# A change to a kernel

A Trainium2 kernel in raw Bass. Each change is traced through the code before it is run; then its result is given, and at the end why.

## The inputs

From the reference program:

~~~python
D_MODEL = 1024
BATCH = 1
SEQ = 1024
DEPTH = 2
DEC_BATCH = 1
DEC_SEQ = 64
PAST_LEN = 256
CHUNK = 64
QBLOCK = 128
ROPE_THETA = 500000.0
EPS = 1e-6
HEAD_DIM = 64
ROT_DIM = HEAD_DIM // 4
A_HEADS = 8
A_KV_HEADS = 2
IDX_HEADS = 8
IDX_DIM = 32
IDX_ROT = IDX_DIM // 4
TOPK_MAX = 256
B_HEADS = 8
Q_RANK = 256
KV_RANK = 128
B_NOPE = 64
B_ROPE = 32
B_VDIM = 64
C_HEADS = 8
D_HEADS = 8
D_FF = 2816
CONV_W = 3
N_EVEN = (DEPTH + 1) // 2
N_ODD = DEPTH // 2
EVEN_SPLIT = [A_HEADS * HEAD_DIM, A_KV_HEADS * HEAD_DIM, A_KV_HEADS * HEAD_DIM,
              IDX_HEADS * IDX_DIM, IDX_DIM, IDX_HEADS, Q_RANK, KV_RANK, B_ROPE]
ODD_SPLIT = [C_HEADS * HEAD_DIM] * 3 + [C_HEADS] + [D_HEADS * HEAD_DIM] * 3
EVEN_IN = sum(EVEN_SPLIT)
ODD_IN = sum(ODD_SPLIT)
EVEN_MIX = A_HEADS * HEAD_DIM + B_HEADS * B_VDIM
ODD_MIX = (C_HEADS + D_HEADS) * HEAD_DIM
kernel_name = 'hybrid_dsa_mla_fox_stickbreak_convffn_step'
~~~

The reference program's inputs, by name, type and shape:

~~~text
x_prompt: float32 [1, 1024, 1024]
x_sample: float32 [1, 64, 1024]
cache_a_k: float32 [1, 1, 256, 2, 64]
cache_a_v: float32 [1, 1, 256, 2, 64]
cache_a_idx_k: float32 [1, 1, 256, 32]
cache_b_latent: float32 [1, 1, 256, 128]
cache_b_rope: float32 [1, 1, 256, 32]
cache_c_k: float32 [1, 1, 256, 8, 64]
cache_c_v: float32 [1, 1, 256, 8, 64]
cache_c_logf: float32 [1, 1, 256, 8]
cache_d_k: float32 [1, 1, 256, 8, 64]
cache_d_v: float32 [1, 1, 256, 8, 64]
state_ffn_conv: float32 [2, 1, 2, 2816]
g_mix: float32 [2, 1024]
g_ffn: float32 [2, 1024]
g_final: float32 [1024]
w_in_even: float32 [1, 1024, 1480]
g_b_q: float32 [1, 256]
g_b_kv: float32 [1, 128]
w_b_uq: float32 [1, 256, 768]
w_b_ukv: float32 [1, 128, 1024]
w_o_even: float32 [1, 1024, 1024]
w_in_odd: float32 [1, 1024, 3080]
b_forget: float32 [1, 8]
w_o_odd: float32 [1, 1024, 1024]
w_up: float32 [2, 1024, 5632]
w_conv: float32 [2, 3, 2816]
b_conv: float32 [2, 2816]
w_down: float32 [2, 2816, 1024]
~~~

## The kernel

This version passes the check below. Parts that the changes do not touch are left out, as marked.

~~~python
import math
from contextlib import ExitStack
import concourse.bass as bass
from concourse import mybir
F32 = mybir.dt.float32
F32R = mybir.dt.float32r
BF16 = mybir.dt.bfloat16
ALU = mybir.AluOpType
ACT = mybir.ActivationFunctionType
AX_X = mybir.AxisListType.X
ds = bass.ds
P = 128
D = 1024
KD = D // P
SEQ, DEC, PAST = 1024, 64, 256
NT = SEQ // P
TOK = SEQ + DEC
# ... lines 18 to 22 left out
A_IN, C_IN, D_IN = 1480, 1544, 1536
# ... lines 24 to 26 left out
NF = FF // P
NEG = -1.0e30
GONE = -3.4e38
ROPE_COLS = 2 * (8 + 4 + 16)
RA, RI, RB = 0, 16, 24
FROM = 1
class Phase:
    free = []
    last = []
# ... lines 36 to 41 left out
        Phase.last = self.sems
        return self.ctx.__exit__(*a)
    def sb(self, name, shape, dt=F32):
        return self.ctx.enter_context(self.nc.sbuf_tensor(f"{self.name}_{name}", shape, dt))
    def twin(self, name, shape):
        return twin(self.nc, self.ctx, f"{self.name}_{name}", shape)
    def ps(self, name, shape=(P, 512), dt=F32):
        return self.ctx.enter_context(self.nc.psum_tensor(f"{self.name}_{name}", list(shape), dt))
    def sem(self, name):
        self.sems.append(Phase.free.pop(0))
        return self.sems[-1]
# ... lines 53 to 76 left out
        Phase.last = []
        return self.ctx.enter_context(self.nc.Block())
    @staticmethod
    def provide(nc, ctx):
        Phase.free = [ctx.enter_context(nc.semaphore(f"stage_sem{j}")) for j in range(SEMAPHORES)]
        shared = {x: ctx.enter_context(nc.semaphore(x)) for x in SHARED}
        Phase.unset, Phase.last = Phase.free + list(shared.values()), []
        return shared
SEMAPHORES = 84
# ... lines 86 to 105 left out
def is_last(i):
    return isinstance(i, int) and i == NT
# ... lines 108 to 114 left out
class Norm:
    def __init__(self, ph, nc, consts, x, g_dram):
        self.nc, self.x = nc, x
        self.ident = consts["ident"]
        self.g_dram = g_dram
# ... lines 120 to 146 left out
    def dve_norm(self, dve, i):
# ... lines 148 to 153 left out
        v.tensor_scalar(self.hn[0:n, :], self.x(i)[0:n], self.stat[0:n, 2:3], None, ALU.mult).then_inc(self.hn_ready, 1)
# ... lines 155 to 162 left out
    def dve_scale_g(self, dve, i, lo, n=P):
        if isinstance(i, int) and i == 0:
            dve.wait_ge(self.g_in, FROM + 16)
        for b in range(2):
            dve.wait_ge(self.ht_ready, FROM + i * 2 + b + 1)
            self.nc.vector.tensor_tensor(lo[b], self.tp[b][:].rearrange("p (k t) -> p k t", k=4)[:, :, 0:n],
                                         bc(self.gT[:, 4 * b:4 * b + 4], n), ALU.mult).then_inc(self.hf_ready, 1)
    def act_hi(self, act, i, hi, lo):
        for b in range(2):
            act.wait_ge(self.hf_ready, FROM + i * 2 + b + 1)
            self.nc.scalar.activation(hi[b], lo[b], ACT.Copy).then_inc(self.hi_ready, 1)
    def dve_lo(self, dve, i, hi, lo, lo_r):
        for b in range(2):
            dve.wait_ge(self.hi_ready, FROM + i * 2 + b + 1)
            self.nc.vector.tensor_tensor(lo_r[b], lo[b], hi[b].bitcast(F32), ALU.subtract).then_inc(self.lo_ready, 1)
def three_passes(nc, out, lhs, rhs, first, last, on_top=False):
# ... lines 179 to 188 left out
        nc.tensor.matmul(bank, one, one.unsqueeze(1).to_broadcast([P, 4, P]), start=True, stop=True)
FAR = KD - 1
def twin(nc, ctx, name, shape, side="left"):
    raw = ctx.enter_context(nc.sbuf_tensor(name, shape, F32, side=side))
    at = nc.sbuf_top if side == "right" else nc.sbuf_base - 4 * math.prod(shape[1:])
    return raw, nc.alloc_sbuf_tensor_at(f"{name}_r", shape, F32R, offset=at)
class Ahead:
    def __init__(self, shared, name, w_dram, homes, low, late=(), pairs=False, x=None):
        self.w_dram, self.homes, self.low, self.late, self.pairs, self.x = w_dram, homes, low, late, pairs, x
        self.soon = [k for k in range(FAR) if k not in late]
        self.order = self.soon + list(late) + [FAR]
# ... lines 200 to 205 left out
    def fetch(self, sp, k, home, sem):
        for p, r in self.rows_of(k):
            sp.dma_start(home[p], self.w_dram[r]).then_inc(sem, 16)
    def count(self, ks):
        return 16 * sum(len(self.rows_of(k)) for k in ks)
    def fetch_soon(self, sp):
        for k in self.soon:
            self.fetch(sp, k, self.homes[k], self.soon_in)
    def fetch_late(self, sp):
        for k in self.late:
            self.fetch(sp, k, self.homes[k], self.late_in)
    def wait(self, eng, k):
        if k in self.late:
# ... lines 219 to 225 stand in the diff
    gw = [494, 494, 492] if even else [386] * 4 if fox else [512] * 3
    go = [sum(gw[:g]) for g in range(ng)]
    order = list(range(KD)) if pre is None else pre.order
    ident = consts["ident"]
    with Phase(nc, f"proj_{kind}") as ph:
        sb, sem = ph.sb, ph.sem
        whi = sb("whi", [P, KD, width], F32R)
        wraw, wlo = ph.twin("wlo", [P, KD if pre is None else KD - FAR, width])
        raw_of, low_of = [[w[:, k, :] for k in range(KD if pre is None else KD - FAR)] for w in (wraw, wlo)]
        if pre is not None:
            raw_of, low_of = pre.homes + raw_of, pre.low + low_of
        x = sb("x", [P, D]) if pre is None else pre.x
# ... lines 238 to 243 left out
            return parts(hhi[slot], 0, span(i)[0])
        def rest_of(i, slot):
            return parts(hraw[slot], 0, span(i)[0])
# ... lines 247 to 253 stand in the diff
        w_in = [sem(f"w_in{j}") for j in range(2 * ng if pre is None else 1)]
        w_hi, w_lo = sem("w_hi"), sem("w_lo")
        x_in, trig_in = sem("x_in"), sem("trig_in")
# ... lines 257 to 263 left out
            patterns = sb("patterns", [P, 3, P])
            ident_in, patterns_in, eps_set, spread = sem("ident_in"), sem("patterns_in"), sem("eps_set"), sem("spread")
        dve_rope, zeroed, rr_done = sem("dve_rope"), sem("zeroed"), sem("rr_done")
# ... lines 267 to 282 stand in the diff
            cqT_ready, qb_mm, qb_cp, qbT_ready, gq_in, qbT_stored = (
                sem("cqT_ready"), sem("qb_mm"), sem("qb_cp"), sem("qbT_ready"), sem("gq_in"),
                sem("qbT_stored"))
# ... lines 286 to 292 left out
        def _(sp):
            def load_w():
                if pre is not None:
                    pre.fetch(sp, FAR, raw_of[FAR], w_in[0])
                    return
                for g in range(ng):
# ... lines 299 to 301 left out
                    for k in range(KD):
                        c = slice(go[g], go[g] + gw[g])
                        sp.dma_start(raw_of[k][:, c], w_dram[k * P:(k + 1) * P, c]).then_inc(w_in[2 * g + k // 4], 16)
            def load(i):
                if not is_first(i):
                    sp.wait_ge(norm.hn_ready, FROM + i)
                if is_last(i):
                    sp.dma_start(x[0:DEC, :], x_src[1]).then_inc(x_in, 16)
                else:
                    sp.dma_start(x[:], rows(x_src[0], i * P, P)).then_inc(x_in, 16)
            def store(i):
                n, pre, r0 = (DEC, "s", 0) if is_last(i) else (P, "p", i * P)
                def put(name, src):
                    sp.dma_start(rows(out[f"{pre}_{name}"], r0, n), src).then_inc(stored, 16)
                if not even:
                    sp.wait_ge(proj_act, FROM + ng * i + ng)
                    put(f"{kind}_k", proj[0:n, 512:1024])
                    put(f"{kind}_v", proj[0:n, 1024:1536])
                    return
                sp.wait_ge(post, FROM + i + 1)
                put("a_k", proj[0:n, 512:640])
                put("a_v", proj[0:n, 640:768])
# ... lines 324 to 329 stand in the diff
            def load_cache():
                def put(home, name):
                    rows = dram[name][0, 0]
                    rows = rows.rearrange("(b p) g d -> p b (g d)", p=P) if len(rows.shape) == 3 else rows.rearrange("(b p) d -> p b d", p=P)
                    sp.dma_start(home, rows).then_inc(cache_in, 16)
                if even:
# ... lines 336 to 339 left out
                    put(dst["v"][:, NT:NT + 2, :], "cache_a_v")
                else:
                    put(rows4.rearrange("p b c n -> p b (c n)"), f"cache_{kind}_k")
                    put(dst["v"][:, NT:NT + 2, :], f"cache_{kind}_v")
            if pre is None:
                load(0)
                sp.dma_start(ident[:], dram["patterns"][0]).then_inc(ident_in, 16)
# ... lines 347 to 350 left out
            if fox:
                sp.dma_start(dst["bf"][:], dram["b_forget"][0:1, :].to_broadcast([P, 8])).then_inc(few_in, 16)
                sp.dma_start(dst["past"][:], dram["cache_c_logf"][0, 0].rearrange("(b p) h -> p b h", p=P)).then_inc(few_in, 16)
            if even:
                sp.dma_start(trig[:], dram["trig"].rearrange("t p n -> p t n")).then_inc(trig_in, 16)
                sp.dma_start(gq[:], dram["g_b_q"][0:1, :].to_broadcast([P, QR])).then_inc(gq_in, 16)
                sp.dma_start(gkv[:], dram["g_b_kv"][0:1, :].to_broadcast([P, KVR])).then_inc(gq_in, 16)
                sp.dma_start(wuq[:], dram["w_b_uq"][0].rearrange("(k p) n -> p k n", p=P)).then_inc(gq_in, 16)
                sp.dma_start(patterns[:], dram["patterns"][1:4].rearrange("j p n -> p j n")).then_inc(patterns_in, 16)
            if pre is not None:
# ... lines 361 to 366 left out
            for i in (NT - 3, NT - 2, NT - 1, NT):
                store(i)
            sp.wait_ge(stored, FROM + TILES * 16 * nstore)
# ... lines 370 to 376 stand in the diff
            if even:
                s.preload_act_table_set("sqrt_and_others")
            def split_w(g, ks=order):
                c = slice(go[g], go[g] + gw[g])
                for k in ks:
                    if pre is None:
# ... lines 383 to 385 left out
                    elif g == 0:
                        pre.wait(act, k)
                    s.activation(whi[:, k, c], raw_of[k][:, c], ACT.Copy).then_inc(w_hi, 1)
            def cache():
                for b in range(2):
                    act.wait_ge(cache_tp, FROM + b + 1)
                    c0 = SEQ + b * P
                    if even:
                        s.activation(dst["kaT"][:, c0:c0 + P], tq[b][:, 0:P], ACT.Copy)
                        s.activation(dst["kiT"][:, c0:c0 + P], tq[b][:, P:2 * P], ACT.Copy)
                        s.activation(dst["latT"][:, c0:c0 + P], tq[b][:, 2 * P:3 * P], ACT.Copy)
                        s.activation(dst["krT"][64:96, c0:c0 + P], tq[b][64:96, 3 * P:4 * P], ACT.Copy).then_inc(cache_cp, 1)
                    else:
                        s.activation(dst["kT"][:, :, c0:c0 + P], tq[b][:].rearrange("p (c t) -> p c t", c=4),
                                     ACT.Copy).then_inc(cache_cp, 1)
# ... lines 401 to 412 left out
            def feature_major(i):
                n, q, kk, _ = span(i)
                act.wait_ge(tq_ready, FROM + ntq * i + 1)
                s.activation(dst["qaT" if even else "qT"][:, :, q], tq[0][:].rearrange("p (c t) -> p c t", c=4)[:, :, 0:n],
                             ACT.Copy, scale=HD ** -0.5).then_inc(tq_act, 1)
                act.wait_ge(tq_ready, FROM + ntq * i + 2)
                if even:
# ... lines 420 to 422 left out
                    s.activation(dst["krT"][64:96, kk], tq[1][64:96, 3 * P:3 * P + n], ACT.Copy).then_inc(tq_act, 1)
                else:
                    s.activation(dst["kT"][:, :, kk], tq[1][:].rearrange("p (c t) -> p c t", c=4)[:, :, 0:n],
                                 ACT.Copy).then_inc(tq_act, 1)
            def up_query(i):
                for g in range(2):
                    act.wait_ge(qb_mm, FROM + 2 * i + g + 1)
                    s.activation(qb[:, 4 * g:4 * g + 4, :].rearrange("p h d -> p (h d)"), tq[g][:, 0:384],
                                 ACT.Copy).then_inc(qb_cp, 1)
            def up_query_T(i):
                for g in range(2):
                    act.wait_ge(qb_tp, FROM + 2 * i + g + 1)
                    if g == 0:
                        act.wait_ge(qbT_stored, FROM + i * 16)
                    s.activation(qbT[:, 4 * g:4 * g + 4, :], tq[g][0:96, :].rearrange("p (h t) -> p h t", h=4),
                                 ACT.Copy, scale=96 ** -0.5).then_inc(qbT_ready, 1)
# ... lines 439 to 446 left out
            for i, slot in steps(act):
# ... lines 448 to 462 left out
                for g in range(ng):
                    act.wait_ge(mm_ready, FROM + ng * i + g + 1)
                    n = span(i)[0]
                    s.activation(proj[0:n, go[g]:go[g] + gw[g]], mm[g][0:n, 0:gw[g]], ACT.Copy).then_inc(half_act if is_last(i) else proj_act, 1)
                    if even and g == 0 and not is_first(i):
                        up_query(i - 1)
                if even and not is_first(i):
                    up_query_T(i - 1)
                act.wait_ge(proj_act, FROM + ng * i + ng)
                vt = span(i)[3]
                if even:
                    act.wait_ge(dve_step, FROM + i)
                    s.activation(norm.junk[:, 0:QR], proj[:, 1064:1320], ACT.Square, scale=QR ** -0.5,
                                 accum_out=nst[:, 0:1]).then_inc(sq_done, 1)
                    s.activation(norm.junk[:, QR:QR + KVR], proj[:, 1320:1448], ACT.Square, scale=KVR ** -0.5,
# ... lines 478 to 480 left out
                    s.activation(one(dst["wi"], i), proj[:, 1056:1064], ACT.Copy, scale=8 ** -0.5)
                if fox:
                    s.activation(one(dst["fc"], vt), proj[:, 1536:1544], ACT.Copy)
# ... lines 484 to 492 stand in the diff
            x1, x2 = src[:, :, off:off + half], src[:, :, off + half:off + 2 * half]
            tr = one(trig, i)
            cos = tr[:, tab:tab + half].unsqueeze(1).to_broadcast([P, nh, half])
            sin = tr[:, tab + half:tab + 2 * half].unsqueeze(1).to_broadcast([P, nh, half])
            r = [rot[:, j, 0:nh * half].rearrange("p (h d) -> p h d", h=nh) for j in range(4)]
            v.tensor_tensor(r[0], x1, cos, ALU.mult).then_inc(dve_rope, 1)
            v.tensor_tensor(r[1], x2, sin, ALU.mult).then_inc(dve_rope, 1)
            v.tensor_tensor(r[2], x1, sin, ALU.mult).then_inc(dve_rope, 1)
            v.tensor_tensor(r[3], x2, cos, ALU.mult).then_inc(dve_rope, 1)
            dve.wait_ge(dve_rope, FROM + cnt + 4)
            v.tensor_tensor(x1, r[0], r[1], ALU.subtract).then_inc(dve_rope, 1)
            v.tensor_tensor(x2, r[2], r[3], ALU.add).then_inc(dve_rope, 1)
# ... lines 505 to 507 left out
        def _(dve):
            v = nc.vector
            def split_w(g, js=range(KD)):
                c = slice(go[g], go[g] + gw[g])
                for j in js:
                    k = order[j]
                    dve.wait_ge(w_hi, FROM + g * KD + j + 1)
                    v.tensor_tensor(low_of[k][:, c], raw_of[k][:, c], whi[:, k, c].bitcast(F32),
                                    ALU.subtract).then_inc(w_lo, 1)
            def scale(i, slot):
# ... lines 518 to 528 left out
            def latents(i):
# ... lines 530 to 533 left out
                v.scalar_tensor_tensor(lat, proj[:, 1320:1448], nst[:, 5:6], gkv[:], ALU.mult, ALU.mult).then_inc(dve_step, 1)
# ... lines 535 to 539 left out
            def feature_major(i):
                n, q, _, _ = span(i)
                dve.wait_ge(tq_ready, FROM + 3 * i + 3)
                v.tensor_copy(cqT, tq[2][:, 2 * P:4 * P].rearrange("p (c t) -> p c t", c=2)).then_inc(cqT_ready, 1)
                v.tensor_scalar(dst["qiT"][:, :, q], tq[2][:, 0:2 * P].rearrange("p (c t) -> p c t", c=2)[:, :, 0:n],
                                32 ** -0.5, None, ALU.mult).then_inc(cqT_ready, 1)
            def rotate_up(i):
                dve.wait_ge(qb_cp, FROM + 2 * i + 2)
                rope(v, dve, i, qb, RB, 8, 96, 64, 16, 24 * i + 18)
# ... lines 549 to 560 left out
            if even:
                dve.wait_ge(cache_in, FROM + 80)
                v.tensor_copy(ci.rearrange("p b (c d) -> p b c d", c=4),
                              ci1.unsqueeze(2).to_broadcast([P, 2, 4, 32])).then_inc(spread, 1)
            for i, slot in steps(dve):
# ... lines 566 to 580 left out
                if even and is_first(i):
                    dve.wait_ge(ident_in, FROM + 16)
                    v.tensor_copy(consts["ident_bf"][:], ident[:])
                    dve.wait_ge(patterns_in, FROM + 16)
                    for j, m in enumerate(("mask_chunk", "mask_causal", "mask_strict")):
                        v.tensor_scalar(consts[m][:], patterns[:, j, :], NEG, None, ALU.mult)
# ... lines 587 to 589 left out
                if even and not is_first(i):
                    rotate_up(i - 1)
            for g in range(ng):
                dve.wait_ge(half_act, FROM + g + 1)
                z = proj[0:DEC, go[g]:go[g] + gw[g]]
                v.tensor_tensor(z, mm[g][DEC:P, 0:gw[g]], z, ALU.add).then_inc(proj_act, 1)
            if even:
# ... lines 597 to 603 stand in the diff
            def multiply(i, slot, g):
                if not is_first(i):
                    pe.wait_ge(proj_act, FROM + ng * (i - 1) + g + 1)
                cols = slice(go[g], go[g] + gw[g])
                for j, k in enumerate(order):
# ... lines 609 to 611 left out
                    if is_last(i):
# ... lines 613 to 616 left out
            def transposes(i):
# ... lines 618 to 634 left out
                t.transpose(tq[1][0:96, 3 * P:4 * P], stage[:, P:P + 96], ident[:]).then_inc(tq_ready, 1)
# ... lines 636 to 641 left out
            def up_query(i):
                pe.wait_ge(cqT_ready, FROM + 2 * i + 1)
                for g in range(2):
                    pe.wait_ge(tq_act, FROM + 2 * i + g + 1)
                    for c in range(2):
                        last = t.matmul(tq[g][:, 0:384], cqT[:, c, :], wuq[:, c, 384 * g:384 * (g + 1)],
                                        start=(c == 0), stop=(c == 1))
                    last.then_inc(qb_mm, 1)
            def up_query_T(i):
                pe.wait_ge(dve_rope, FROM + 24 * i + 24)
                for g in range(2):
                    for h in range(4):
                        last = t.transpose(tq[g][0:96, h * P:(h + 1) * P], qb[:, 4 * g + h, :], ident[:])
                    last.then_inc(qb_tp, 1)
# ... lines 656 to 677 left out
            for i, slot in steps(pe):
# ... lines 679 to 684 left out
                if not is_last(i):
# ... lines 686 to 689 left out
                if even and not is_first(i):
                    up_query(i - 1)
                for g in range(2, ng):
                    multiply(i, slot, g)
                if even and is_first(i):
                    pe.wait_ge(gq_in, FROM + 48)
# ... lines 696 to 705 stand in the diff
    return DEC if t == NT else P
def blocks(t, g):
    w = key_tile(t)[0]
    return [(b, min(P, w - b * P)) for b in range(4 * g, min(4 * g + 4, (w + P - 1) // P))]
PAIRS = 4
ALL = [(p, t) for p in range(PAIRS) for t in range(TILES)]
SAMPLE_LAST = ([(p, t) for p in range(2) for t in range(6)] + [(p, t) for p in range(2) for t in (6, 7)] +
               [(p, t) for p in range(2, PAIRS) for t in range(NT)] + [(p, NT) for p in range(PAIRS)])
EXPAND = {1: [0, 1], 2: [2], 3: [3], 4: [4], 5: [5], 6: [6], 7: [7], 8: [8]}
class Units:
    def __init__(self, order):
        self.order = order
    def chunks(self, i):
        w = key_tile(self.order[i][1])[0]
# ... lines 720 to 731 left out
def search_steps():
    at, done = {}, 0
    for i in range(len(ALL)):
        n = (2 if i in TWICE else 1) if i <= SEARCH_ENDS else 0
        at[i] = list(range(done, done + n))
# ... lines 737 to 769 left out
def attention(nc, dram, consts, kind, src, home, fetch=None, soon=None):
    ident, ident_bf = consts["ident"], consts["ident_bf"]
    stick, mla, fox, dsa = kind == "d", kind == "b", kind == "c", kind == "a"
    mask = None if dsa else consts[{"b": "mask_chunk", "c": "mask_causal", "d": "mask_strict"}[kind]]
    units = Units(SAMPLE_LAST if dsa else ALL)
    order, chunks, chunks_until = units.order, units.chunks, units.chunks_until
# ... lines 776 to 784 left out
    with Phase(nc, f"att_{kind}", "sync") as ph:
        sb, sem = ph.sb, ph.sem
        if mla:
            q, wkv, q_in, w_in = (soon[x] for x in ("q", "wkv", "q_in", "w_in"))
# ... lines 789 to 810 left out
        S = [ph.ps(f"s{h}", (P, SEQ)) for h in range(2)]
# ... lines 812 to 857 left out
        def _(eng):
            if fetch is not None:
                if fetch.x is not None:
                    eng.dma_start(fetch.x[:], dram["x1"][0:P]).then_inc(fetch.x_in, 16)
# ... lines 862 to 870 left out
        def _(pool):
            g = nc.gpsimd
            if mla or fox:
                g.memset(hidden[:, 0:SEQ - P], 0.0).then_inc(cleared, 1)
                g.tensor_copy(hidden[:, SEQ - P:], mask[:]).then_inc(cleared, 1)
            if fox:
                g.memset(src["qT"][:, :, TOK:], 0.0).then_inc(staged, 1)
# ... lines 878 to 1026 left out
        def pieces_of(eng, by, i, kind, group=None):
# ... lines 1028 to 1031 left out
        def _(act):
            s_ = nc.scalar
            def sigmoids(i, c):
                p, t = order[i]
                n, c0, cw = queries(t), chunks(i)[c][1], chunks(i)[c][2]
                for h in range(2):
# ... lines 1038 to 1040 left out
                    s_.activation(rest[i % 2][h][0:n, c0:c0 + cw], scores_of(i, h, n, c), ACT.Sigmoid,
                                  scale=-1.0).then_inc(rest_done[h], 1)
# ... lines 1043 to 1088 left out
            for i in range(n_units):
                if mla and i >= 2:
                    output(i - 2)
                first, second = ((i + 2, 0), (i + 2, 1)) if ahead == 3 else ((i + 1, 1), (i + 2, 0))
# ... lines 1093 to 1110 left out
        def _(dve):
# ... lines 1112 to 1135 left out
            def sample_mask():
                w, at = src["work"][NT][0:DEC, :], src["bias_at"][NT]
                dve.wait_ge(found, FROM + 2 * rounds)
                v_.tensor_scalar(src["bias"][0:DEC, at:at + key_tile(NT)[0]], w, -3.2e38, NEG, ALU.is_gt, ALU.mult).then_inc(found, 1)
# ... lines 1140 to 1146 left out
            def scan(i, h):
# ... lines 1148 to 1153 left out
                v_.tensor_tensor_scan(left[i % 2][h][0:n, SEQ - w:SEQ][:, ::-1], r, r, 1.0, ALU.mult, ALU.bypass).then_inc(scan_done[h], 1)
            def weigh(i, h):
# ... lines 1156 to 1162 left out
                v_.tensor_tensor(pr, pr, left[i % 2][h][0:n, SEQ - w + 1:SEQ + 1], ALU.mult).then_inc(prob_ready[h], 1)
# ... lines 1164 to 1175 left out
            def settle(step):
# ... lines 1177 to 1182 left out
                else:
                    v_.tensor_scalar(top["bits"][:], top["ok"][:], 1.0, None, ALU.subtract).then_inc(settled, 1)
# ... lines 1185 to 1203 left out
            def room_for_ties():
                not_above(range(n_top)).then_inc(told, 1)
                dve.wait_ge(told, FROM + 6)
                v_.tensor_tensor(spare[:], top["cnt"][:], top["over"][:], ALU.subtract).then_inc(told, 1)
                dve.wait_ge(told, FROM + 7)
                v_.tensor_scalar(spare[:], spare[:], TIE, None, ALU.mult).then_inc(told, 1)
                dve.wait_ge(told, FROM + 8)
            def select(t, told_before, part):
# ... lines 1212 to 1216 left out
                if part == 0:
                    dve.wait_ge(told, FROM + told_before)
                    v_.tensor_scalar(tied, w, bar, -TIE, ALU.is_equal, ALU.mult).then_inc(told, 1)
                elif part == 1:
                    v_.tensor_scalar(out, w, bar, -TIE, ALU.is_lt, ALU.mult).then_inc(told, 1)
# ... lines 1222 to 1224 left out
                elif part == 3:
                    dve.wait_ge(told, FROM + told_before + 3)
                    v_.scalar_tensor_tensor(left_over, left_over, 0.0, tied, ALU.is_lt, ALU.mult).then_inc(told, 1)
# ... lines 1228 to 1290 left out
SEARCHED = [6, 5, 3, 7, 4, 2]
BY_DVE = 3
TIE = 2.0 ** 100
def search_state(sb):
    n = len(SEARCHED)
    I32 = mybir.dt.int32
    return {"cnt": sb("top_cnt", [P, n]), "limit": sb("top_limit", [P, n]), "over": sb("top_over", [P, n]),
            "bits": sb("top_bits", [P, n], I32), "cand": sb("top_cand", [P, n], I32), "ok": sb("top_ok", [P, n], I32),
            "spare": sb("top_spare", [P, n])}
def load_keys(eng, dram, soon, p):
# ... lines 1301 to 1307 stand in the diff
        relu = [sb(f"relu{s}", [P, 4, 512]) for s in range(2)]
# ... lines 1309 to 1337 stand in the diff
        def _(pool):
            g = nc.gpsimd
            g.memset(bias[:, at[0]:at[2]], 0.0).then_inc(set_up, 1)
            pool.wait_ge(set_up, FROM + 1)
            for t in range(2):
                b1 = at[t] + key_tile(t)[0]
                g.memset(bias[0:P // 2, b1 - P // 2:b1], NEG).then_inc(set_up, 1)
            pool.wait_ge(set_up, FROM + 3)
            g.memset(bias[DEC:P, at[NT]:at[NT] + key_tile(NT)[0]], 0.0)
        @block.scalar
        def _(act):
            for u, (t, c0, cw, c) in enumerate(units):
                n = queries(t)
                act.wait_ge(s_ready, FROM + u + 1)
# ... lines 1352 to 1360 stand in the diff
                v.memset(top["over"][:, j:j + 1], float(w - TOPK_P))
                v.memset(top["limit"][:, j:j + 1], float(w - TOPK_P if j < BY_DVE else w + 1 - 2 * TOPK_P))
            for u, (t, c0, cw, c) in enumerate(units):
                n = queries(t)
                wk = work[t][0:n, c0:c0 + cw]
                dve.wait_ge(relu_done, FROM + u + 1)
                for r in range(4):
                    f = wi[0:n, t, 4 * c + r:4 * c + r + 1]
                    if c == 0 and r == 0:
                        v.tensor_scalar(wk, relu[u % 2][0:n, r, 0:cw], f, None, ALU.mult).then_inc(acc_done, 1)
# ... lines 1371 to 1376 stand in the diff
                dve.wait_ge(acc_done, FROM + 4 * u + 4)
                if t < NT:
                    v.memset(work[t][0:P // 2, w - P // 2:w], -3.0e38)
# ... lines 1380 to 1382 left out
def forget(nc, consts, dst, out):
    with Phase(nc, "forget", "sync") as ph:
        sb, sem = ph.sb, ph.sem
        fc, bf, past = dst["fc"], dst["bf"], dst["past"]
# ... lines 1387 to 1392 left out
        fk, fq = sb("fk", [GROUPS, KEYS], F32R), sb("fq", [GROUPS, TILES * P], F32R)
# ... lines 1394 to 1407 left out
        def move(eng, by, j, copy):
            what, p, c0, n = pieces[j]
            eng.wait_ge(spread, FROM + j + 1)
            copy(dst[what][:, p, c0:c0 + n], tp[j % 4][:, 0:n]).then_inc(moved[by], 1)
        def bank(b):
            return slice(b * 512, min(b * 512 + 512, KEYS))
        ident = consts["ident"]
# ... lines 1415 to 1432 left out
        def _(dve):
            v = nc.vector
            v.tensor_tensor(u[:], fc[:], bf[:].unsqueeze(1).to_broadcast([P, KT, 8]), ALU.add).then_inc(biased, 1)
# ... lines 1436 to 1441 left out
            v.scalar_tensor_tensor(u[:], u[:], 0.0, e[:], ALU.min, ALU.subtract).then_inc(logf_done, 1)
# ... lines 1443 to 1477 left out
        def _(act):
# ... lines 1479 to 1482 left out
            s.activation(e[:], e[:], ACT.Exp, scale=-1.0).then_inc(exp_done, 1)
            act.wait_ge(exp_done, FROM + 1)
            s.activation(e[:], e[:], ACT.Ln, bias=1.0).then_inc(ln_done, 1)
            for b in (0, 2):
                act.wait_ge(tp_ready, FROM + b + 1)
                n = bank(b).stop - bank(b).start
                s.activation(lfT[:, bank(b)], tp[b][0:GROUPS, 0:n], ACT.Copy).then_inc(tp_out["act"], 1)
# ... lines 1490 to 1527 left out
def dve_sums(nc, dve, raw, sums, before):
    v = nc.vector
    v.tensor_tensor(raw[:, 4], raw[:, 2], raw[:, 3], ALU.add).then_inc(sums, 1)
    v.tensor_tensor(raw[:, 2], raw[:, 0], raw[:, 2], ALU.subtract).then_inc(sums, 1)
    dve.wait_ge(sums, FROM + before + 1)
    v.tensor_tensor(raw[:, 5], raw[:, 4], raw[:, 0], ALU.subtract).then_inc(sums, 1)
    dve.wait_ge(sums, FROM + before + 3)
    v.tensor_tensor(raw[:, 6], raw[:, 1], raw[:, 5], ALU.subtract).then_inc(sums, 1)
def act_high(nc, act, raw, high, sums, hi, before, batches=range(3)):
    for b in batches:
# ... lines 1538 to 1540 left out
        nc.scalar.activation(high[:, j0:j1], raw[:, j0:j1], ACT.Copy).then_inc(hi, 1)
def dve_low(nc, dve, low, high, sums, hi, lo, j, batches=range(3)):
    for b in batches:
# ... lines 1544 to 1547 left out
        nc.vector.tensor_tensor(low[1][:, j0:j1], low[0][:, j0:j1], high[:, j0:j1].bitcast(F32), ALU.subtract).then_inc(lo, 1)
def output_projection(nc, dram, consts, layer, pre, x_src, mixed, nxt):
    with Phase(nc, f"out_{layer}") as ph:
        sb, sem = ph.sb, ph.sem
# ... lines 1552 to 1761 left out
        for name, at in self.fixed.items():
# ... lines 1763 to 1782 left out
def conv_up(nc, dram, consts, layer, hT, first):
    with Phase(nc, f"up_{layer}") as ph:
        sb, sem = ph.sb, ph.sem
# ... lines 1786 to 1896 left out
        def _(act):
# ... lines 1898 to 1915 left out
            def first_tap(m):
# ... lines 1917 to 1920 left out
                for t0, g0, n in ((0, 0, SEQ), (SEQ, SEAM, DEC)):
                    last = s_.activation(cv[:, t0:t0 + n], G[m % 2][:, g0:g0 + n], ACT.Identity,
                                         scale=tap[:, m:m + 1], bias=tap[:, 3 * NF + m:3 * NF + m + 1])
# ... lines 1924 to 1946 left out
            def soon(what):
# ... lines 1948 to 1975 left out
        def _(dve):
# ... lines 1977 to 2040 left out
            def soon(what):
# ... lines 2042 to 2106 left out
def conv_down(nc, dram, consts, layer, first, out, x_next, fetch, spare):
    wdn = dram["w_down"][layer]
    last_layer = x_next is None
    with Phase(nc, f"dn_{layer}") as ph:
        sb, sem = ph.sb, ph.sem
# ... lines 2112 to 2306 left out
        def _(pool):
# ... lines 2308 to 2313 left out
            for i in range(CHUNKS):
                order = prepared_order(i)
# ... lines 2316 to 2336 left out
        def _(dve):
# ... lines 2338 to 2374 left out
            def final(pos, t):
# ... lines 2376 to 2381 left out
                v.scalar_tensor_tensor(y[0:n, pos % 2, :], xres[0:n, t, :], stat[0:n, 2, t:t + 1], g_final[0:n, :], ALU.mult,
                                       ALU.mult).then_inc(y_ready, 1)
# ... lines 2384 to 2442 left out
        def _(pe):
# ... lines 2444 to 2481 left out
            nc.tensor.transpose(Y[0:4 * NF, 3 * 512:3 * 512 + P], tail[:].rearrange("p j c -> p (j c)"), consts["ident"][:]).then_inc(tail_tp, 1)
# ... lines 2483 to 2512 left out
def hybrid_step(nc, dram, out):
    with ExitStack() as ctx:
        shared = Phase.provide(nc, ctx)
        def sb(name, shape, dt=F32):
            return ctx.enter_context(nc.sbuf_tensor(name, shape, dt))
        ident, ident_bf = sb("ident", [P, P]), sb("ident_bf", [P, P], BF16)
        masks = {n: sb(n, [P, P], BF16) for n in ("mask_chunk", "mask_causal", "mask_strict")}
        eps = sb("eps", [P, 1])
        consts = {"ident": ident, "ident_bf": ident_bf, "eps": eps, **masks}
        def tensor(stack, name, shape, dt=F32, side="left"):
            return stack.enter_context(nc.sbuf_tensor(name, shape, dt, side=side))
        def homes(stack, name, width):
            return [[w[:, k, :] for k in range(FAR)] for w in twin(nc, stack, name, [P, FAR, width], side="right")]
# ... lines 2526 to 2532 left out
        dram["a"] = nc.dram_tensor("scratch_a", (NF, P, TOK), F32, kind="Internal").ap()
        dram["s"] = nc.dram_tensor("scratch_s", (NG - 1, 4, P, 512), F32, kind="Internal").ap()
        x0 = (dram["x_prompt"][0], dram["x_sample"][0])
        x1 = (dram["x1"][0:SEQ], dram["x1"][SEQ:TOK])
        far, wo, ff, up = ExitStack(), ExitStack(), ExitStack(), ExitStack()
        with ExitStack() as even:
            def esb(name, shape, dt=F32):
                return tensor(even, name, shape, dt)
            widths = [key_tile(t)[0] for t in range(TILES)]
            src = {"qaT": esb("qaT", [P, 4, TOK]), "kaT": esb("kaT", [P, KEYS]), "v": esb("va", [P, KT, P]),
# ... lines 2543 to 2549 stand in the diff
            src["top"] = search_state(esb)
            with ExitStack() as both:
                soon = {"q": [tensor(both, f"q{s}", [96, 2, TOK]) for s in range(2)],
# ... lines 2553 to 2559 stand in the diff
            spare = nc.sbuf_top
            pre = Ahead(shared, "wo_even", dram["w_o_even"][0], *homes(wo, "wo_even", D), pairs=True)
            attention(nc, dram, consts, "a", src, mixed_a[0], pre)
        nxt = ffn_state(0)
        output_projection(nc, dram, consts, 0, pre, x0, (mixed_a, mixed_b), nxt)
        wo.close()
        conv_up(nc, dram, consts, 0, (mixed_a, mixed_b), nxt)
        up.close()
        w_odd = dram["w_in_odd"][0]
        soon = twin(nc, far, "wc_soon", [P, FAR - 4, C_IN], side="right")
        wc = [[soon[r][:, k, :] for k in range(FAR - 4)] +
              [m[r][:].rearrange("p k t -> p (k t)")[:, j * C_IN:(j + 1) * C_IN] for m in (mixed_a, mixed_b) for j in range(2)]
              for r in range(2)]
        pre = Ahead(shared, "w_c", w_odd[:, 0:C_IN], *wc, x=tensor(far, "x_c", [P, D], side="right"))
        conv_down(nc, dram, consts, 0, nxt, out, x1, pre, spare)
        ff.close()
        near, wd = ExitStack(), ExitStack()
        for kind, c0, w in (("c", 0, C_IN), ("d", C_IN, D_IN)):
            with ExitStack() as odd:
# ... lines 2579 to 2584 left out
                if kind == "c":
# ... lines 2586 to 2589 left out
                    pre = Ahead(shared, "w_d", w_odd[:, C_IN:C_IN + D_IN], *homes(wd, "w_d", D_IN),
                                x=tensor(wd, "x_d", [P, D], side="right"))
                    attention(nc, dram, consts, kind, src, mixed_c[0], pre)
                else:
                    wd.close()
                    mixed_d = twin(nc, near, "mixed_d", [P, 4, TOK], side="right")
                    pre = Ahead(shared, "wo_odd", dram["w_o_odd"][0], *homes(wo, "wo_odd", D))
# ... lines 2597 to 2616 left out
def _constants():
# ... lines 2618 to 2626 left out
    trig = np.concatenate(tabs, axis=1).astype(f).reshape(TILES, P, ROPE_COLS)
# ... lines 2628 to 2636 left out
    arrays, dram, out = {}, {}, {}
    for name, a in [(n, _np.ascontiguousarray(inputs[n])) for n in _INS] + list(_constants().items()):
        arrays[f"in_{name}_dram"] = a
        dram[name] = nc.dram_tensor(f"in_{name}_dram", a.shape, _mybir.dt.from_np(a.dtype), kind="ExternalInput").ap()
# ... lines 2641 to 2643 left out
        dram[name] = nc.dram_tensor(f"scratch_{name}", shape, F32, kind="Internal").ap()
# ... lines 2645 to 2647 left out
~~~

## The check

Each version is built for the chip and then run in the instruction-level simulator with its race detector on. The run must end, and the outputs must be finite and agree with the reference within bounds. A version can fail by a data race, a semaphore race, a deadlock, NaN or inf, wrong values, a read of memory that it has not written, or a refusal by the build. The simulator fills memory that was never written with NaN and refuses most reads of bytes that still belong to an earlier tile.

## Change 1, to the kernel above

~~~diff
--- before.py
+++ after.py
@@ -219,7 +219,7 @@
             eng.wait_ge(self.late_in, FROM + self.count(self.late))
         else:
             eng.wait_ge(self.soon_in, FROM + self.count(self.soon))
-def projection(nc, dram, consts, kind, x_src, g_dram, w_dram, dst, out, pre=None):
+def projection(nc, dram, consts, kind, x_src, g_dram, w_dram, dst, out, pre=None, late=None):
     even, fox = kind == "even", kind == "c"
     width = w_dram.shape[1]
     ng = 4 if fox else 3
@@ -247,7 +247,7 @@
         def low_part(i, slot):
             return parts(hhi[slot], DEC, DEC) if is_last(i) else parts(hlo[slot])
         proj = sb("proj", [P, width])
-        trig = sb("trig", [P, TILES, ROPE_COLS]) if even else None
+        trig = late["trig"] if even else None
         norm = Norm(ph, nc, consts, lambda i: x[:], g_dram)
         mm = [ph.ps(f"mm{g}") for g in range(ng)]
         tq = [ph.ps(f"tq{g}") for g in range(6 - ng)]
@@ -267,16 +267,14 @@
         if even:
             gq = sb("gq", [P, QR])
             gkv = sb("gkv", [P, KVR])
-            wuq = sb("wuq", [P, 2, 768])
+            wuq = late["wuq"]
             qbT = sb("qbT", [96, 8, P])
             nst = sb("nst", [P, 6])
-            free, at = sb("free", [P, 2784]), [0]
+            free, at = sb("free", [P, 2784 - 1664]), [0]
             def take(n):
                 at[0] += n
                 return free[:, at[0] - n:at[0]]
-            qb = take(8 * 96).rearrange("p (h d) -> p h d", h=8)
-            rot = take(4 * 10 * 16).rearrange("p (j n) -> p j n", j=4)
-            cqT = take(2 * P).rearrange("p (c t) -> p c t", c=2)
+            qb, rot, cqT = late["qb"][:], late["rot"][:], late["cqT"][:]
             aq, cqn, lat = take(4 * P), take(QR), take(KVR)
             stage = take(P + 96)
             sq_done, rt_done = sem("sq_done"), sem("rt_done")
@@ -324,6 +322,8 @@
                 put("a_idx_k", proj[0:n, 1024:1056])
                 put("b_latent", lat[0:n, :])
                 put("b_rope", proj[0:n, 1448:1480])
+                if is_last(i):
+                    return
                 sp.wait_ge(qbT_ready, FROM + 2 * i + 2)
                 sp.sem_inc(passed, 1)
                 sp.dma_start(dram["qbT"][:, :, span(i)[1]].rearrange("h d t -> d h t"), qbT[:, :, 0:n]).then_inc(qbT_stored, 16)
@@ -370,7 +370,7 @@
             if fox:
                 sp.wait_ge(few_in, FROM + 32)
             if even:
-                sp.wait_ge(qbT_stored, FROM + TILES * 16)
+                sp.wait_ge(qbT_stored, FROM + NT * 16)
         @block.scalar
         def _(act):
             s = nc.scalar
@@ -484,9 +484,6 @@
                 vs = slice(640, 768) if even else slice(1024, 1536)
                 s.activation(one(dst["v"], vt), proj[:, vs], ACT.Copy).then_inc(kept, 1)
             feature_major(NT)
-            if even:
-                up_query(NT)
-                up_query_T(NT)
             if fox:
                 s.preload_act_table_set("natural_log_exp_and_others")
         def rope(v, dve, i, src, tab, nh, hd, off, half, cnt):
@@ -597,7 +594,6 @@
                 rotate(NT)
                 latents(NT)
                 feature_major(NT)
-                rotate_up(NT)
         @block.tensor
         def _(pe):
             t = nc.tensor
@@ -696,10 +692,7 @@
                 if even and not is_first(i):
                     up_query_T(i - 1)
             transposes(NT)
-            if even:
-                up_query(NT)
-                up_query_T(NT)
-            else:
+            if not even:
                 spin(nc, mm[0][:], consts, 6)
 TILES = NT + 1
 def queries(t):
@@ -1301,7 +1294,7 @@
     eng.dma_start(soon["wkv"][p % 2][:], dram["w_b_ukv"][0, :, p * 2 * P:(p + 1) * 2 * P]).then_inc(soon["w_in"][p % 2], 16)
 def load_queries(eng, dram, soon, p):
     eng.dma_start(soon["q"][p % 2][:], dram["qbT"][2 * p:2 * p + 2].rearrange("h d t -> d h t")).then_inc(soon["q_in"][p % 2], 16)
-def index_scores(nc, dram, consts, src, soon):
+def index_scores(nc, dram, consts, src, soon, late):
     with Phase(nc, "index") as ph:
         sb, sem = ph.sb, ph.sem
         work = src["work"]
@@ -1309,29 +1302,62 @@
         S = [ph.ps(f"s{s}", (P, 2048)) for s in range(2)]
         s_ready, relu_done, acc_done = sem("s_ready"), sem("relu_done"), sem("acc_done")
         set_up = sem("set_up")
+        qbT = sb("qbT", [96, 4, DEC])
+        up_mm, up_out, turned, up_tp, up_kept, up_stored = (sem(x) for x in ("up_mm", "up_out", "turned", "up_tp", "up_kept", "up_stored"))
+        qb, rot, cqT, wuq, trig = (late[x] for x in ("qb", "rot", "cqT", "wuq", "trig"))
         block = ph.block()
         qiT, kiT, wi, bias, at, top = (src[x] for x in ("qiT", "kiT", "wi", "bias", "bias_at", "top"))
         order = [NT] + SEARCHED
         units = [(t, c0, min(512, key_tile(t)[0] - c0), c) for t in order for c0 in range(0, key_tile(t)[0], 512) for c in range(2)]
+        first = units.index((7, 0, 512, 0))
+        query_at = [S[(first + g) % 2][0:DEC, 0:384] for g in range(2)]
+        turned_at = S[(first + 3) % 2][0:96, 0:1024].rearrange("p (r c) -> p r c", r=2)[:, :, 0:4 * DEC].rearrange(
+            "p r (h t) -> p r h t", h=4)
         def heads(s, n, cw):
             return S[s][:].rearrange("p (r c) -> p r c", r=4)[0:n, :, 0:cw]
         @block.sync
         def _(sp):
             for p in range(2):
                 load_keys(sp, dram, soon, p)
-                load_queries(sp, dram, soon, p)
+                sp.dma_start(soon["q"][p][:, :, 0:SEQ], dram["qbT"][2 * p:2 * p + 2, :, 0:SEQ].rearrange("h d t -> d h t")).then_inc(
+                    soon["q_in"][p], 16)
+            sp.wait_ge(up_kept, FROM + 3)
+            sp.dma_start(dram["qbT"][4:8, :, SEQ:TOK].rearrange("h d t -> d h t"), qbT[:]).then_inc(up_stored, 16)
+            sp.wait_ge(up_stored, FROM + 16)
         @block.tensor
         def _(pe):
+            def up_query(g):
+                pe.wait_ge(relu_done, FROM + first + g + 1)
+                for c in range(2):
+                    last = nc.tensor.matmul(query_at[g], cqT[:, c, 0:DEC], wuq[:, c, 384 * g:384 * (g + 1)],
+                                            start=(c == 0), stop=(c == 1))
+                last.then_inc(up_mm, 1)
+            def up_query_T():
+                pe.wait_ge(relu_done, FROM + first + 4)
+                pe.wait_ge(turned, FROM + 6)
+                for h in range(8):
+                    last = nc.tensor.transpose(turned_at[:, h // 4, h % 4, :], qb[0:DEC, h, :], consts["ident"][0:DEC, 0:DEC])
+                last.then_inc(up_tp, 1)
             for u, (t, c0, cw, c) in enumerate(units):
                 k0 = key_tile(t)[1] + c0
                 n = queries(t)
                 if u >= 2:
                     pe.wait_ge(relu_done, FROM + u - 1)
+                if u == first + 2:
+                    pe.wait_ge(up_out, FROM + 1)
+                if u == first + 3:
+                    pe.wait_ge(up_out, FROM + 2)
+                if u == first + 5:
+                    pe.wait_ge(up_kept, FROM + 3)
                 for r in range(4):
                     hp = slice(32 * r, 32 * r + 32)
                     last = nc.tensor.matmul(heads(u % 2, n, cw)[:, r, :], qiT[hp, c, t * P:t * P + n], kiT[hp, k0:k0 + cw],
                                             start=True, stop=True)
                 last.then_inc(s_ready, 1)
+                if first < u <= first + 2:
+                    up_query(u - first - 1)
+                if u == first + 4:
+                    up_query_T()
             pe.wait_ge(relu_done, FROM + len(units))
             spin(nc, S[0][:, 0:512], consts, 14)
         @block.gpsimd
@@ -1352,9 +1378,33 @@
                 if u >= 2:
                     act.wait_ge(acc_done, FROM + 4 * (u - 1))
                 nc.scalar.activation(relu[u % 2][0:n, :, 0:cw], heads(u % 2, n, cw), ACT.Relu).then_inc(relu_done, 1)
+                if first < u <= first + 2:
+                    g = u - first - 1
+                    act.wait_ge(up_mm, FROM + g + 1)
+                    nc.scalar.activation(qb[0:DEC, 4 * g:4 * g + 4, :].rearrange("p h d -> p (h d)"), query_at[g],
+                                         ACT.Copy).then_inc(up_out, 1)
+                if u == first + 4:
+                    act.wait_ge(up_tp, FROM + 1)
+                    for p in range(2):
+                        nc.scalar.activation(soon["q"][p][:, :, SEQ:TOK], turned_at[:, 0, 2 * p:2 * p + 2, :], ACT.Copy,
+                                             scale=96 ** -0.5).then_inc(up_kept, 1)
+                    nc.scalar.activation(qbT[:], turned_at[:, 1], ACT.Copy, scale=96 ** -0.5).then_inc(up_kept, 1)
         @block.vector
         def _(dve):
             v = nc.vector
+            def rotate_up():
+                dve.wait_ge(up_out, FROM + 2)
+                x1, x2 = qb[0:DEC, :, 64:80], qb[0:DEC, :, 80:96]
+                cos = trig[0:DEC, NT, RB:RB + 16].unsqueeze(1).to_broadcast([DEC, 8, 16])
+                sin = trig[0:DEC, NT, RB + 16:RB + 32].unsqueeze(1).to_broadcast([DEC, 8, 16])
+                r = [rot[0:DEC, j, 0:128].rearrange("p (h d) -> p h d", h=8) for j in range(4)]
+                v.tensor_tensor(r[0], x1, cos, ALU.mult).then_inc(turned, 1)
+                v.tensor_tensor(r[1], x2, sin, ALU.mult).then_inc(turned, 1)
+                v.tensor_tensor(r[2], x1, sin, ALU.mult).then_inc(turned, 1)
+                v.tensor_tensor(r[3], x2, cos, ALU.mult).then_inc(turned, 1)
+                dve.wait_ge(turned, FROM + 4)
+                v.tensor_tensor(x1, r[0], r[1], ALU.subtract).then_inc(turned, 1)
+                v.tensor_tensor(x2, r[2], r[3], ALU.add).then_inc(turned, 1)
             v.memset(top["cand"][:].bitcast(F32), 0.0)
             for j, t in enumerate(SEARCHED):
                 w = key_tile(t)[0]
@@ -1371,6 +1421,8 @@
                     else:
                         dve.wait_ge(acc_done, FROM + 4 * u + r)
                         v.scalar_tensor_tensor(wk, relu[u % 2][0:n, r, 0:cw], f, wk, ALU.mult, ALU.add).then_inc(acc_done, 1)
+                if u == first + 1:
+                    rotate_up()
                 w = key_tile(t)[0]
                 if c == 0 or c0 + cw < w:
                     continue
@@ -2543,7 +2595,11 @@
                    "qiT": esb("qiT", [P, 2, TOK]), "kiT": esb("kiT", [P, KEYS]), "wi": esb("wi", [P, TILES, 8]),
                    "latT": esb("latT", [P, KEYS]), "krT": esb("krT", [96, KEYS]),
                    "bias_at": [sum(widths[:t]) for t in range(TILES)]}
-            projection(nc, dram, consts, "even", x0, dram["g_mix"][0], dram["w_in_even"][0], src, out)
+            query = ExitStack()
+            late = {"trig": tensor(query, "trig", [P, TILES, ROPE_COLS], side="right"), "wuq": tensor(query, "wuq", [P, 2, 768], side="right"),
+                    "qb": tensor(query, "qb", [P, 8, 96], side="right"), "rot": tensor(query, "rot", [P, 4, 160], side="right"),
+                    "cqT": tensor(query, "cqT", [P, 2, P], side="right")}
+            projection(nc, dram, consts, "even", x0, dram["g_mix"][0], dram["w_in_even"][0], src, out, late=late)
             src["bias"] = esb("bias", [P, sum(widths)], BF16)
             src["work"] = {t: esb(f"scores{t}", [P, widths[t]]) for t in sorted(SEARCHED) + [NT]}
             src["best"] = esb("sample_best", [P, 8])
@@ -2553,7 +2609,8 @@
                         "wkv": [tensor(both, f"wkv{s}", [P, 2 * P]) for s in range(2)],
                         "q_in": [shared[f"q_in{s}"] for s in range(2)],
                         "w_in": [shared[f"wkv_in{s}"] for s in range(2)]}
-                index_scores(nc, dram, consts, src, soon)
+                index_scores(nc, dram, consts, src, soon, late)
+                query.close()
                 mixed_b = twin(nc, far, "mixed_b", [P, 4, TOK], side="right")
                 attention(nc, dram, consts, "b", src, mixed_b[0], soon=soon)
             mixed_a = twin(nc, far, "mixed_a", [P, 4, TOK], side="right")
~~~

### Trace

1. Hunks in order.
 - `projection` gains `late`; `trig`, `wuq`, `qb`, `rot`, `cqT` come from it, and `free` shrinks by 1664.
 - `store(NT)` returns before the `qbT_ready` wait, `passed` and `qbT_stored`; the final wait becomes `NT * 16`.
 - ACT, DVE and PE lose `up_query`, `up_query_T` and `rotate_up` for tile NT.
 - `index_scores` gains `late`, a `qbT` buffer [96, 4, 64], six semaphores, and the views `query_at` and `turned_at` in `S`.
 - SP loads only columns 0:SEQ of q, then stores heads 4..7 of the sample.
 - PE, ACT and DVE gain the sample's query work around unit `first`.
 - The caller allocates `late` on the right side, and closes it after `index_scores`.

2. Does `free` still hold its pieces? Removed: qb 768 + rot 640 + cqT 256 = 1664. Remaining: aq 512 + cqn 256 + lat 128 + stage 224 = 1120 = 2784 - 1664. `rot` [P,4,160] is the old 640 split by j=4. Exact.

3. Is the tail of `projection` balanced? Stores 0..7 give `qbT_stored` 8*16 = 128, and the wait is `FROM + NT * 16` = FROM + 128. ACT's waits `FROM + i * 16` run to i = 7, needing 112. `store(7)` waits `qbT_ready` FROM+16, produced by `up_query_T(7)`, called by ACT in step NT. The removed pieces form a chain: PE `up_query(NT)`, ACT's copy, DVE's turn, PE's transposes, ACT's copy. All five calls are gone, so no printed half waits alone. `passed` now reaches 8; no printed line waits on it, so a wait for 9 cannot be tested. The final `stored` wait counts only `put` increments, and all five puts precede the new return.

4. Who makes the sample's `cqT`? DVE `feature_major(NT)` still copies `tq[2][:, 2 * P:4 * P]` into it, and `rotate(NT)` precedes it, so `rot` is free. Before the change PE waited for that copy; now its reader lies in the next phase. The next DVE instruction writes qiT for NT, which index PE already reads across the same phase boundary in its first unit. The `cqT` copy is earlier on that queue, and its reader comes later. The boundary code itself is left out. `wuq` was waited for through `gq_in`, `trig` is used in the projection, and neither is rewritten.

5. Unit list: order NT,6,5,3,7,4,2. With widths 320, 896, 768, 512, 1024, 640, 384 the unit counts are 2,4,4,2,4,4,2, so tile 7 starts at 12. `(7, 0, 512, 0)` exists and `first` = 12. `query_at` is S[0] and S[1], 384 columns in one bank each. `turned_at` is S[1], banks 0 and 1, each holding 4*64 = 256 columns.

6. First added trips on PE.
 - u=13: heads go to S[1]; `up_query(0)` waits `relu_done` FROM+13, so the Relu of unit 12 has finished with S[0]. `up_mm` becomes FROM+1.
 - ACT u=13: Relu 13, waits `up_mm`, copies, `up_out` FROM+1.
 - PE u=14 waits `up_out` FROM+1 before overwriting S[0]; then `up_query(1)` waits FROM+14, freeing S[1].
 - ACT u=14: Relu 14, then the copy of S[1], `up_out` FROM+2.
 - PE u=15 waits FROM+2 before S[1].
 No bank has two engines in it.

7. Can DVE block the others? At u=13, after its four accumulations, it waits `up_out` FROM+2. That needs Relu 14, which needs `acc_done` FROM+4*13 = FROM+52, units 0..12, already issued. It also needs PE u=14, which asks for `relu_done` FROM+13 and `up_out` FROM+1. Neither depends on DVE beyond unit 12. The `rotate_up` call stands before the `continue`, so it is reached. No cycle.

8. Rotation hazards. Four products, a wait for `turned` FROM+4, then both writes into qb: the reads of x1 and x2 are complete and the products visible. The Trainium skill (VectorE) warns that its DRAIN does not protect a same-engine read after write; this wait supplies the order. The offsets 64:80, 80:96 and trig RB:RB+16, RB+16:RB+32 match the old `rope` arguments. Both DVE inputs start at partition 0.

9. Transposes: PE at u=16 puts heads in S[0], then waits `relu_done` FROM+16 (unit 15 read out of S[1]) and `turned` FROM+6. ACT at u=16 does Relu 16, needing `acc_done` FROM+60, which DVE reaches after unit 14; then it waits `up_tp` and makes three copies. PE u=17 waits `up_kept` FROM+3 before S[1]. The last units 18..21 carry nothing extra, and `spin` uses S[0] after `relu_done` FROM+22. Closed.

10. Operands. `cqT[:, c, 0:DEC]` is K=128, M=64, with `wuq` N=384: fp32 output 1536 bytes, within the 2 KiB bank. The c=0 matmul has start and c=1 accumulates, with nothing between in that bank. A transpose takes [64,96] with a [64,64] identity to [96,64]. Rows 64..127 of qb are not read. The Trainium skill (PSUM) says start clears bits over a bank but not data, so neighbouring head outputs in a bank survive.

11. Query destinations. Heads 0..3 go to `soon["q"][p]` columns 1024:1088 with `turned_at[:, 0, 2p:2p+2]`, shape [96,2,64]. The DMAs write columns 0:1024 of each head; per partition, in elements, 0..1023 and 1088..2111 against 1024..1087 and 2112..2175. These interleave but do not overlap, so their lack of order is harmless. The DMA still adds 16 per q. Attention's later PE reads lie across the phase end. Heads 4..7 go through `qbT` to DRAM: SP waits `up_kept` FROM+3, stores, and waits `up_stored` FROM+16 before the phase ends. The reads of pairs 2 and 3 come later.

12. Space and lifetime. `late` is 2016 + 6144 + 3072 + 2560 + 1024 = 14816 bytes per partition; in projection this only changes side. In index it adds 15840 with `qbT`. Printed residents there: src 53536, bias and scores 28032, q and wkv 19456, relu 16384, about 133 KB with the addition, against about 208 KiB. `query.close()` precedes `mixed_b`, which is first written in attention, so the right stack returns to its former top.

13. Semaphores: index now takes ten of the pool of 84. The recycling lines are left out, and nothing printed shows the pool short. All new waits have a single producing engine, and each counts from FROM.

14. Weighing: no printed step fails. The riskiest new access is the use of S[0] and S[1] as query scratch between live score units; `pe.wait_ge(up_out, FROM + 1)`, its FROM+2 partner and `pe.wait_ge(up_kept, FROM + 3)` close it, with the `relu_done` waits on the entry side. Residual risk lies in any unseen `passed` waiters, the phase boundary and semaphore recycling. A pass is expected.

Verdict before the run: it passes the check (chance of passing: 85 in 100).

### Result

The version passed the check. It also gave the right result on a Trainium2 chip.

## Why change 1 passed

A near version failed with a data race:

~~~text
PsumBankConflict: PSUM bank conflict (core 0): Activation READ(index_s0) and the earlier PE WRITE(index_s0) both use PSUM bank 0, partitions 0-31, and nothing orders them: the earlier instruction is PE instruction #970 and engine Activation is only synchronized with PE instructions through #968.
Prior Instruction I-2227 :  PE Matmult out=[dt.float32@index_s0_set+128:[[2048, 64], [1, 384]]] in=[dt.float32@wuq_set+768:[[1536, 128], [1, 384]], dt.float32@cqT_set+128:[[256, 128], [1, 64]]] start_tensor_calc=False stop_tensor_calc=True tile_size=(128, 64) tile_position=(0, 0)  update:S[stage_sem53]++1
[cut]
~~~

From that version to this one (the hunks that bear on the fault; one other is left out):

~~~diff
--- before.py
+++ after.py
@@ -1308,9 +1308,10 @@
         block = ph.block()
         qiT, kiT, wi, bias, at, top = (src[x] for x in ("qiT", "kiT", "wi", "bias", "bias_at", "top"))
-        order = [NT, 6, 5, 3, 4, 7, 2]
+        order = [NT] + SEARCHED
         units = [(t, c0, min(512, key_tile(t)[0] - c0), c) for t in order for c0 in range(0, key_tile(t)[0], 512) for c in range(2)]
-        first = units.index((4, 512, P, 0))
-        beside = [S[(first + g) % 2][:].rearrange("p (r c) -> p r c", r=4)[:, :, P:512] for g in range(2)]
-        turned_at = beside[1][0:96, 1:3, 0:4 * DEC].rearrange("p r (h t) -> p r h t", h=4)
+        first = units.index((7, 0, 512, 0))
+        query_at = [S[(first + g) % 2][0:DEC, 0:384] for g in range(2)]
+        turned_at = S[(first + 3) % 2][0:96, 0:1024].rearrange("p (r c) -> p r c", r=2)[:, :, 0:4 * DEC].rearrange(
+            "p r (h t) -> p r h t", h=4)
         def heads(s, n, cw):
             return S[s][:].rearrange("p (r c) -> p r c", r=4)[0:n, :, 0:cw]
@@ -1327,9 +1328,11 @@
         def _(pe):
             def up_query(g):
+                pe.wait_ge(relu_done, FROM + first + g + 1)
                 for c in range(2):
-                    last = nc.tensor.matmul(beside[g][0:DEC, 0, :], cqT[:, c, 0:DEC], wuq[:, c, 384 * g:384 * (g + 1)],
+                    last = nc.tensor.matmul(query_at[g], cqT[:, c, 0:DEC], wuq[:, c, 384 * g:384 * (g + 1)],
                                             start=(c == 0), stop=(c == 1))
                 last.then_inc(up_mm, 1)
             def up_query_T():
+                pe.wait_ge(relu_done, FROM + first + 4)
                 pe.wait_ge(turned, FROM + 6)
                 for h in range(8):
@@ -1351,7 +1355,7 @@
                                             start=True, stop=True)
                 last.then_inc(s_ready, 1)
-                if first <= u < first + 2:
-                    up_query(u - first)
-                if u == first + 2:
+                if first < u <= first + 2:
+                    up_query(u - first - 1)
+                if u == first + 4:
                     up_query_T()
             pe.wait_ge(relu_done, FROM + len(units))
@@ -1375,10 +1379,10 @@
                     act.wait_ge(acc_done, FROM + 4 * (u - 1))
                 nc.scalar.activation(relu[u % 2][0:n, :, 0:cw], heads(u % 2, n, cw), ACT.Relu).then_inc(relu_done, 1)
-                if first <= u < first + 2:
-                    g = u - first
+                if first < u <= first + 2:
+                    g = u - first - 1
                     act.wait_ge(up_mm, FROM + g + 1)
-                    nc.scalar.activation(qb[0:DEC, 4 * g:4 * g + 4, :].rearrange("p h d -> p (h d)"), beside[g][0:DEC, 0, :],
+                    nc.scalar.activation(qb[0:DEC, 4 * g:4 * g + 4, :].rearrange("p h d -> p (h d)"), query_at[g],
                                          ACT.Copy).then_inc(up_out, 1)
-                if u == first + 2:
+                if u == first + 4:
                     act.wait_ge(up_tp, FROM + 1)
                     for p in range(2):
~~~

The riskiest access is the sample query product, written by PE into score banks that ACT has just been reading. `first` is 12. At u=13 `up_query(0)` writes S[0], and `pe.wait_ge(relu_done, FROM + first + g + 1)` waits for 13 Relus, so unit 12 has been read out. At u=14 the same line waits for 14 Relus before S[1] is written. In return, PE takes S[0] for unit 14 only after `up_out` FROM+1, and S[1] for unit 15 only after FROM+2.

The near version put the product in columns P:512 of a score bank, beside unit `(4, 512, P, 0)`, with no `relu_done` wait. Its message shows PE #970 writing 384 columns at offset 128 of index_s0 bank 0. ACT was synchronized only through #968. The unnamed reader is likely that unit's Relu, released by `s_ready` before the two query matmuls.

Disjoint columns did not help. The message applies the rule by bank and partitions, and the Trainium skill (PSUM) says disjoint columns of one bank and quadrant still collide on the chip. The passing version runs the product one unit later, after the Relu, in the buffer not holding the current scores.

The trace in hindsight. The forecast was right. Step 6 decided it, with step 9 for the transposes: it placed each query write behind the Relu that empties its buffer. Recounted: 22 units, `first` 12, 52 accumulations before Relu 14, 60 before Relu 16, 14816 bytes for `late`. Steps 3, 4 and 13 left open whether anything waits on `passed`, the phase boundary and the recycling of the 84 semaphores. The simulator pass settles them for this version there, and the chip run gave the right result. Step 12 used tile widths and key counts whose definitions are left out.

To carry over. When work is added to a score buffer in PSUM, check that its PE writes and the other engine's reads of the same bank and quadrant are ordered, one way or the other, since unused columns of that bank give no protection.
